# A change to a kernel

A Trainium2 kernel in raw Bass. Each change is traced through the code before it is run; then its result is given, and at the end why.

## The inputs

From the reference program:

~~~python
D_MODEL = 1024
BATCH = 1
SEQ = 512
DEPTH = 2
GROUP_WIDTH = D_MODEL // 4
HEAD_DIM = 64
N_HEADS_A = GROUP_WIDTH // HEAD_DIM
DIFF_DH = HEAD_DIM // 2
N_HEADS_B = GROUP_WIDTH // HEAD_DIM
CONV_CH = GROUP_WIDTH
CONV_GROUPS = 4
CONV_K = 31
N_HEADS_D = GROUP_WIDTH // HEAD_DIM
DILATED_CFG = ((128, 1), (512, 4), (2048, 16))
GRID_W = 64
NA_KH_MAX = 8
NA_KW = 16
ROPE_THETA = 10000.0
Q_BLOCK = 128
N_GROUPS = 4
EXPERTS_PER_GROUP = 8
N_EXPERTS = N_GROUPS * EXPERTS_PER_GROUP
TOP_K_INNER = 2
D_EXPERT = D_MODEL // 2
MOE_BLOCK = 256
EPS = 1e-6
NEG_INF = -1e30
W_A = 3 * N_HEADS_A * HEAD_DIM
W_B = 3 * N_HEADS_B * HEAD_DIM
W_C = 2 * CONV_CH
W_D = 3 * N_HEADS_D * HEAD_DIM
P_IN = W_A + W_B + W_C + W_D
kernel_name = "hybrid_parallel_mixer_hmoe_block"
F32 = jnp.float32
_drawn_inputs = setup_inputs
def setup_inputs(seed: int = 0) -> dict:
    key = jax.random.key(seed)
    ks = jax.random.split(key, 24)
    L, D = DEPTH, D_MODEL
    nrm = lambda k, shp, sc: jax.random.normal(k, shp, F32) * sc
    return {
        "x": nrm(ks[0], (BATCH, SEQ, D), 1.0),
        "c": nrm(ks[1], (BATCH, D), 1.0),
        "w_ada": nrm(ks[2], (L, D, 6 * D), 0.5 * D ** -0.5),
        "b_ada": nrm(ks[3], (L, 6 * D), 0.01),
        "g_norm1": 1.0 + nrm(ks[4], (L, D), 0.05),
        "g_norm2": 1.0 + nrm(ks[5], (L, D), 0.05),
        "w_in": nrm(ks[6], (L, D, P_IN), D ** -0.5),
        "diff_lambda": nrm(ks[7], (L, 4, DIFF_DH), 0.1),
        "diff_subln": 1.0 + nrm(ks[8], (L, 2 * DIFF_DH), 0.05),
        "na_rpb": nrm(ks[9], (L, N_HEADS_B, 2 * NA_KH_MAX - 1, 2 * NA_KW - 1), 0.05),
        "conv_dw": nrm(ks[10], (L, CONV_K, CONV_CH), CONV_K ** -0.5),
        "conv_b": nrm(ks[11], (L, CONV_CH), 0.01),
        "conv_norm_g": 1.0 + nrm(ks[12], (L, CONV_CH), 0.05),
        "conv_norm_b": nrm(ks[13], (L, CONV_CH), 0.01),
        "w_out": nrm(ks[14], (L, D, D), D ** -0.5),
        "w_router_group": nrm(ks[15], (L, D, N_GROUPS), D ** -0.5),
        "w_router_expert": nrm(ks[16], (L, N_GROUPS, D, EXPERTS_PER_GROUP), D ** -0.5),
        "w_exp_gate": nrm(ks[17], (L, N_EXPERTS, D, D_EXPERT), D ** -0.5),
        "w_exp_up": nrm(ks[18], (L, N_EXPERTS, D, D_EXPERT), D ** -0.5),
        "w_exp_down": nrm(ks[19], (L, N_EXPERTS, D_EXPERT, D), D_EXPERT ** -0.5),
        "g_final": 1.0 + nrm(ks[20], (D,), 0.05),
    }
def setup_inputs(seed=0):
    import zlib
    import numpy as np
    out = dict(_drawn_inputs(seed))
    spreads = {}
    factors = {'b_ada': 3.309,
     'g_norm1': 3.564,
     'diff_lambda': 6.464,
     'diff_subln': 4.313,
     'na_rpb': 8.0,
     'conv_b': 8.0,
     'conv_norm_g': 5.059,
     'conv_norm_b': 24.344}
    for name, (base, spread) in spreads.items():
        noise = np.random.default_rng([zlib.crc32(name.encode()), seed]).standard_normal(out[name].shape)
        drawn = base * np.exp(spread * noise) if base else spread * noise
        out[name] = jnp.asarray(drawn.astype(out[name].dtype))
    for name, factor in factors.items():
        out[name] = (out[name] * factor).astype(out[name].dtype)
    return out
~~~

## The kernel

This version passes the check below. Parts that the changes do not touch are left out, as marked.

~~~python
import itertools
from contextlib import ExitStack
import concourse.bass as bass
from concourse import mybir
ALU = mybir.AluOpType
ACT = mybir.ActivationFunctionType
AX_X = mybir.AxisListType.X
F32 = mybir.dt.float32
I32 = mybir.dt.int32
U32 = mybir.dt.uint32
P = 128
D, S, DEPTH = 1024, 512, 2
TT = S // P
KD = D // P
NMOD = 6
GW = D // 4
HD = 64
DIFF = HD // 2
NH = GW // HD
P_IN = 3 * GW * 3 + 2 * GW
TAPS = 31
HALO = TAPS // 2
GRID_W, GRID_H, NA_W = 64, S // 64, 16
RPB_H, RPB_W = 15, 31
NG, EPG = 4, 8
NE = NG * EPG
DE = D // 2
KE = DE // P
NLOG = NG + NE
EPS = 1e-6
NEG = -1e30
HALF = P // 2
# ... lines 33 to 36 left out
WIN_COLS = [(8 * GW, 512), (6 * GW, 512), (10 * GW, 256), (0, 512), (2 * GW, 256), (3 * GW, 512), (5 * GW, 256)]
ADA_STEPS = [1, 9, 12, 29]
NORM1_UNITS = 4
GROUPS = "DAB"
# ... lines 41 to 47 stand in the diff
    C_AT[_k] = _n
    _n += _w
NCONST = _n
UNITS = [(g, hp, t, h) for g in GROUPS for hp in range(2) for t in range(TT) for h in (range(2) if g == "A" else [None])]
NU = len(UNITS)
# ... lines 53 to 60 left out
MEAN_STEP = NU + 1
MOD_LAG = 2
# ... lines 63 to 68 stand in the diff
    return [u for u in turned_at(step - 1) if UNITS[u][3] != 0]
BOTH_CLOSE = TURN_STEP[LAST_U["A"]] + 1
# ... lines 71 to 92 left out
        order += [("exp", l, n) for n in range(3 * NE)]
    return order
# ... lines 95 to 101 stand in the diff
    return sum((ORDER[n][0] == "exp") == expert for n in AT[POS[unit] % SLOTS:POS[unit] + 1:SLOTS])
NMAP = 2 * NU
def view(t, offset, dims):
    return bass.AP(t.tensor if isinstance(t, bass.AP) else t, offset, dims)
# ... lines 106 to 115 left out
        assert key not in at
# ... lines 117 to 190 left out
def program(nc, a):
    bank_of = plan_banks()
    ctx = ExitStack()
    with ctx:
        def sb(name, shape, dt=F32):
            return ctx.enter_context(nc.sbuf_tensor(name, shape, dt))
        def sem(name):
            return ctx.enter_context(nc.semaphore(name))
        def dram(name, shape, dt=F32):
            return nc.dram_tensor(name, shape, dt, kind="Internal").ap()
        xn2_d = [dram(f"xn2_d{l}", (S, D)) for l in range(DEPTH)]
# ... lines 202 to 207 stand in the diff
        yT = hT
        arena = sb("arena", [P, 9216])
        xs = arena[:, 0:TT * D].rearrange("p (t d) -> p t d", t=TT)
        qkT = {g: arena[:, 2048 * i:2048 * i + 2048].rearrange("p (f s) -> p f s", f=4) for i, g in enumerate(GROUPS)}
# ... lines 212 to 220 left out
        masks = sb("masks", [P, 2, S])
# ... lines 222 to 228 left out
        tmp = sb("tmp", [P, 2, S])
        lower = [probs[:, 2 * k:2 * k + 2, :].rearrange("p a s -> p (a s)") for k in range(2)] \
            + [probsT[:, :, :, :].rearrange("p a t q -> p (a t q)"), tmp[:, :, :].rearrange("p a s -> p (a s)")]
        yrow = [(lower[t], arena[:, (4 + t) * D:(5 + t) * D]) for t in range(TT)]
        rT = sb("rT", [P, 2, P])
        early_sum = [arena[:, 4096 + 512 * i:4096 + 512 * i + 512] for i in range(4)]
        cst = sb("cst", [P, NCONST])
# ... lines 236 to 257 stand in the diff
        shifted = arena[:, 4096 + KD * NLOG:4096 + 2 * KD * NLOG].rearrange("p (k e) -> p k e", k=KD)
        shift_sum = arena[:, 4096 + 2 * KD * NLOG:4096 + 2 * KD * NLOG + NLOG]
        shift_row = arena[:, 4096 + 2 * KD * NLOG + NLOG:4096 + 2 * KD * NLOG + 2 * NLOG]
        lg = z[:, 0, HALO:HALO + TT * NLOG].rearrange("p (t e) -> p t e", t=TT)
# ... lines 262 to 268 left out
        sums = prob[3][:, 0:TT * NE + NE].rearrange("p (t e) -> p t e", t=TT + 1)
        rkc = prob[1][:, 256:256 + TT * NE + NE]
        rk = rkc[:, 0:TT * NE].rearrange("p (t e) -> p t e", t=TT)
# ... lines 272 to 278 stand in the diff
        ahead_up = [probs[:, k, :] for k in range(4)] + [probsT[:, k].rearrange("p a q -> p (a q)") for k in range(2)] \
            + [tmp[:, k, :] for k in range(2)]
        ahead = [[hT[:, k, :] for k in range(KD)], ahead_up]
        dil = masks[:, :, :].rearrange("p a s -> p (a s)")[:, 0:2 * S - P]
        list_parts = prob[3][:, 0:P]
        lst = masks[:, 0, 0:P].bitcast(I32)
        gidx = masks[:, 0, P:2 * P].bitcast(I32)
        empty = masks[:, 0, 2 * P:3 * P]
        gcolumn = sb("gcolumn", [P, 1], I32)
        scolumn = sb("scolumn", [P, 1], I32)
# ... lines 289 to 301 stand in the diff
        early_ready = sem("early_sum_ready")
# ... lines 303 to 331 left out
        over_w = [sem(f"over_weights{l}") for l in range(DEPTH)]
        over_xg = [sem(f"over_tokens{l}") for l in range(DEPTH)]
        over_pe = [sem(f"over_pe{l}") for l in range(DEPTH)]
        over_act = [sem(f"over_act{l}") for l in range(DEPTH)]
        over_dve = [sem(f"over_dve{l}") for l in range(DEPTH)]
        over_out = [sem(f"over_rows{l}") for l in range(DEPTH)]
        x_done = sem("x_done")
# ... lines 339 to 345 stand in the diff
            return bank(key).rearrange("p (a s) -> p a s", a=4)
        def fills(ins, key):
            ins.then_inc(filled[bank_of[key][0]], 1)
        def drains(ins, key):
            ins.then_inc(drained[bank_of[key][0]], 1)
        def await_filled(eng, key):
            eng.wait_ge(filled[bank_of[key][0]], bank_of[key][1] + 1)
# ... lines 353 to 357 left out
        def slot(unit):
            return ring[:, POS[unit] % SLOTS, :, :]
# ... lines 360 to 373 left out
        def await_unit_probs(eng, l, u):
            if u < 2:
                await_filled(eng, (l, "qkT", "B", TT - 1))
            elif u == FIRST_U["A"] + 2:
                await_filled(eng, (l, "o", PAIR_OF[LAST_U["D"]]))
# ... lines 379 to 406 left out
        def expert_bank(l, b):
            return bank_of[(l, "exp", b)][1]
        HE = NE // 2
        def route(dve, link, ada_turned, mod_out, l):
            dve.memset(sums[:, 0, :], 0.0)
            link(dve.memset(hots5[:, TT * NE:], 0.0))
            for t in range(TT):
# ... lines 414 to 416 left out
                ins = dve.scalar_tensor_tensor(lg[:, t, :], bank(key)[:, NLOG * t:NLOG * t + NLOG], rstd[:, t:t + 1], shift_row,
# ... lines 418 to 430 left out
            dve.tensor_tensor(r3(diff), gl, spread(gmax, NG), ALU.subtract).then_inc(rin_ready, 1)
            link(dve.tensor_tensor(r3(eq), gl, spread(gmax, NG), ALU.is_equal))
            link(dve.tensor_tensor(r3(eq), r3(eq), view(cst, C_AT["first"], [[NCONST, P], [0, TT], [1, NG]]), ALU.mult))
# ... lines 434 to 453 left out
            iota = view(cst, C_AT["iota"], [[NCONST, P], [0, TT], [1, NE]])
# ... lines 455 to 459 left out
            for t in range(1, TT):
                ins = dve.tensor_tensor(sums[:, t + 1, :], sums[:, t, :], hots[:, t, :], ALU.add)
# ... lines 462 to 476 left out
                return dve.tensor_tensor(slot_hot, view(cst, C_AT["iota"], [[NCONST, P], [0, 2 * TT], [1, P]]),
                                         view(z, 340, [[W, P], [1, 2 * TT], [0, P]]), ALU.is_equal)
# ... lines 479 to 483 left out
            link(dve.tensor_tensor(widef[:, 0:NE], widef[:, 0:NE], C["bit"][0:1, :], ALU.mult))
# ... lines 485 to 495 left out
            link(dve.tensor_tensor(beq.rearrange("p (n b) -> p n b", b=NBLK), view(cst, C_AT["iota"], [[NCONST, P], [0, 2 * TT], [1, NBLK]]),
                                   view(z, 348, [[W, P], [1, 2 * TT], [0, NBLK]]), ALU.is_equal))
# ... lines 498 to 536 left out
        def experts_dve(dve, l):
# ... lines 538 to 556 left out
            def expert_rows(e, it, j):
                def body(w):
# ... lines 559 to 563 left out
                    dve.tensor_tensor(yexp[j][0:w, 512:D], ps[P - w:P, 6, :], gate[0:w, 1, 512:D], ALU.mult).then_inc(drained[6], 1)
# ... lines 565 to 599 left out
        def _(sp):
            def await_slot_free(unit):
                if POS[unit] >= SLOTS:
                    old = AT[POS[unit] - SLOTS]
                    key = last_use(old)
                    if key:
                        await_filled(sp, key)
                    else:
# ... lines 608 to 610 left out
                        sp.wait_ge(filled[b], expert_bank(lo, b) + e + 1)
            def await_half_used(unit):
                _, lo, e3 = ORDER[AT[POS[unit] - SLOTS]]
                e, c = divmod(e3, 3)
                sp.wait_ge(down_half if c == 2 else gate_up_half, NE * lo + e + 1)
            def load(unit, dst, src):
                await_slot_free(unit)
                sp.dma_start(dst, src).then_inc(slot_in[POS[unit] % SLOTS], 16)
# ... lines 619 to 625 left out
            sp.dma_start(ca[:, :], a["c"].rearrange("b (p k) -> (b p) k", k=KD)).then_inc(consts_in, 16)
            sp.dma_start(cst[:, :], a["consts"]).then_inc(consts_in, 16)
            for u in range(NORM1_UNITS):
                load_ada(0, u)
                if u == 1:
                    sp.dma_start(x[:, :, :], a["x"].rearrange("b (t p) d -> p (b t) d", p=P)).then_inc(x_in, 16)
            def load_rows(l):
                with on_overflow(sp, l):
                    sp.wait_ge(over_out[l], 16 * NE * (NBLK - 1))
                for j in range(2):
                    sp.wait_ge(yrow_out[j], 16 * HE * (l + 1))
                yv = yexp_d[l].rearrange("(k t p) d -> t k p d", k=2, p=P)
                for t in range(0, TT, 2):
                    sp.dma_start(yrow[t][1], yv[t, 1]).then_inc(yrow_in[t], 16)
            for l in range(DEPTH):
                for n, (c0, w) in enumerate(WIN_COLS):
                    unit = UNIT["win", l, n]
                    if l and n == 2:
                        load_rows(l - 1)
                        sp.wait_ge(yrow_in[TT - 2], 16 * l)
                        sp.wait_ge(yrow_in[TT - 1], 16 * l)
# ... lines 647 to 657 left out
                w3 = [a[name][l].rearrange("(i j) (p k) n -> i j p (k n)", j=2, p=P)
                      for name in ("w_exp_gate", "w_exp_up", "w_exp_down")]
                def first_expert_unit(n):
                    j, c = divmod(n, 3)
                    unit = UNIT["exp", l, n]
# ... lines 663 to 668 stand in the diff
                for h in range(2):
                    sp.dma_start(hT[:, 4 * h:4 * h + 4, :].rearrange("p k n -> p (k n)"), w3[0][1, 0][:, 2048 * h:2048 * h + 2048])\
                        .then_inc(ahead_in[0][h], 16)
                for n in range(4, 6):
                    first_expert_unit(n)
                sp.wait_ge(slots_ready, 2 * l + 2)
                if not ADA_NEXT[l]:
                    sp.wait_ge(xg_in[0], 16 * (l * HE + 1))
                sp.dma_start(probs[:, :, :].rearrange("p k n -> p (k n)"), w3[1][1, 0][:, 0:2048]).then_inc(ahead_in[1][0], 16)
                for m, u in ADA_NEXT[l][-1:]:
# ... lines 679 to 685 stand in the diff
                    await_slot_free(unit)
                    load_half(unit, 1, w3[c][n // 6, n // 3 % 2])
                def expert_unit(it, j, c):
                    unit, b = UNIT["exp", l, 18 + 3 * j] + c, (0, 1, 6)[c]
                    sp.wait_ge(down_half if c == 2 else gate_up_half, 2 * it + (NE * l + j - 1))
                    load_half(unit, 0, w3[c][it, j])
                    sp.wait_ge(filled[b], 2 * it + (expert_bank(l, b) + j - 1))
# ... lines 693 to 699 left out
                with on_overflow(sp, l):
                    sp.wait_ge(filled[6], expert_bank(l, 6) + NE)
                    sp.wait_ge(filled[1], expert_bank(l, 1) + NE)
                    flat = [a[name][l].rearrange("e (p k) n -> e p (k n)", p=P) for name in ("w_exp_gate", "w_exp_up", "w_exp_down")]
                    with sp.Fori(0, NBLK - 1) as b, sp.Fori(0, NE) as e:
                        sp.wait_ge(over_xg[l], 16 * NE * b + 16 * e + 16)
                        for c in range(3):
                            sp.dma_start(ring[:, c, :, :].rearrange("p k n -> p (k n)"), flat[c][e]).then_inc(over_w[l], 16)
                    sp.wait_ge(over_pe[l], 4 * NE * (NBLK - 1))
            load_rows(DEPTH - 1)
            for t in range(TT):
                sp.wait_ge(fin_ready, t + 1)
                sp.dma_start(a["out"].rearrange("b (t p) d -> t p (b d)", p=P)[t], x[:, t, :]).then_inc(out_done, 16)
            sp.wait_ge(out_done, 16 * TT)
        @block.gpsimd
        def _(pool):
# ... lines 716 to 722 left out
            pool.memset(z[:, :, HALO + S:], 0.0).then_inc(halo_ready, 1)
            for l in range(DEPTH):
# ... lines 725 to 727 left out
                    await_unit(pool, NORM1_UNITS - 1)
                for n in range(2):
# ... lines 730 to 747 stand in the diff
                rows_b = RPB_H - 1
                await_filled(pool, (l, "v", "B", TT - 1))
                for f in range(2):
                    pool.wait_ge(conv_silu, 2 * l + f + 1)
                    pool.tensor_copy(yT[:, FIRST_F["C"] + f, :], z[:, f, HALO:HALO + S]).then_inc(conv_ready, 1)
# ... lines 753 to 767 left out
                for t in range(TT - 1):
                    for n in range(2):
                        await_drained(pool, (l, "out", t, n))
                        xh = x[:, t, 512 * n:512 * n + 512]
                        pool.tensor_tensor(xh, xh, tmp[:, n, :], ALU.add).then_inc(mixed, 1)
                if l == DEPTH - 1:
                    for n in range(2):
                        await_drained(pool, (l, "out", TT - 1, n))
                    pool.dma_start(gate[:, 0, :], view(a["g_final"], 0, [[0, P], [1, D]])).then_inc(gfin_in, 16)
# ... lines 777 to 780 left out
                def gather(e):
                    def body(w):
                        if e == 0:
                            pool.wait_ge(gidx_ready, l + 1)
                        if e >= 2:
                            pool.wait_ge(filled[4], expert_bank(l, 4) + e - 1)
# ... lines 787 to 790 left out
                def scatter(e):
                    def body(w):
                        pool.wait_ge(drained[5], expert_bank(l, 5) + e + 1)
                        pool.wait_ge(drained[6], expert_bank(l, 6) + e + 1)
# ... lines 795 to 805 left out
                with on_overflow(pool, l):
                    for j in range(2):
                        pool.wait_ge(yrow_out[j], 16 * HE * (l + 1))
# ... lines 809 to 821 left out
        def _(pe):
            ident = C["ident"]
# ... lines 824 to 840 left out
            def ada(l, u):
                key, unit = (l, "ada", u), UNIT["ada", l, u]
                await_unit(pe, unit)
                await_free(pe, key)
# ... lines 845 to 851 stand in the diff
                key = (l, "mod", u)
# ... lines 853 to 859 stand in the diff
                    picked = tmp[:, part, :].rearrange("p (h k r) -> p h k r", h=2, k=KD)
                    for h in range(2):
                        q0 = p0 + 32 * h
                        last = pe.matmul(bank(key)[q0:q0 + 32, 0:KD], C["fold32"], picked[:, h, :, 0],
                                         start=True, stop=True, tile_position=(0, q0))
# ... lines 865 to 878 stand in the diff
                mod(0, u, u)
# ... lines 880 to 884 left out
            for l in range(DEPTH):
# ... lines 886 to 905 left out
                def group_norm(stage):
                    for f in range(2):
# ... lines 908 to 913 left out
                        src = conv[f] if stage == 0 else tmp[:, f, :]
                        fills(pe.matmul(bank(key), C["groupmean"], src, start=True, stop=True), key)
                def early_rows(i):
                    m, u = ADA_EARLY[l][i]
# ... lines 918 to 924 stand in the diff
                    for t in range(TT):
                        if g != "D" and t % 2 == 0:
# ... lines 927 to 951 left out
                def scores(u):
# ... lines 953 to 957 left out
                    for c in range(2):
                        key = (l, "score", u, c)
                        p0, n = (HD * h + DIFF * c, DIFF) if g == "A" else (HD * c, HD)
# ... lines 961 to 1015 left out
                for i in range(NSTEP):
# ... lines 1017 to 1027 left out
                    if i == NU:
                        await_drained(pe, (l, "o", PAIR_OF[LAST_U["D"]]))
# ... lines 1030 to 1052 left out
                pe.wait_ge(table_in, 16 * N_TABLES * (l + 1))
                for t in range(TT + 2):
                    if t < TT:
                        for n in range(2):
                            out_part(t, n, K_A if t < 2 else K_OUT)
                    if t == 0:
# ... lines 1059 to 1065 stand in the diff
                        logits(t - 2)
                half = NORM1_UNITS // 2
# ... lines 1068 to 1071 left out
                    idle_products(5, 1)
                key = (l, "rank")
# ... lines 1074 to 1080 stand in the diff
                if not ADA_NEXT[l]:
                    idle_products(2, 1)
# ... lines 1083 to 1109 left out
                def turn_tokens(e, it, j):
                    pe.wait_ge(xg_in[j], 16 * it + 16 * (l * HE + 1))
                    for half in range(2):
                        b = 3 + half
                        await_bank_free(b, e)
                        for q in range(4):
                            k = 4 * half + q
                            last = pe.transpose(bank_e(b).rearrange("p (a s) -> p a s", a=4)[:, q, :], xg[j][:, k:D:KD], ident)
                        last.then_inc(filled[b], 1)
                def weights_of(e, it, j, c):
                    return UNIT["exp", l, 3 * (e if isinstance(e, int) else 4 + j) + c]
# ... lines 1121 to 1134 stand in the diff
                            last = [pe.matmul(outs[c][HALF * c:HALF * c + HALF, :], lhs(k)[:, 0:HALF], rhs(c, k),
                                              start=(k == 0), stop=(k == n - 1), tile_position=(0, HALF * c)) for c in range(2)]
                        if k == n // 2 - 1:
                            last[1].then_inc(half_used, 1)
                    return last
                def gate_up(e, it, j):
                    own = isinstance(e, int) and e == AHEAD
                    units = [] if own else [weights_of(e, it, j, c) for c in range(2)]
                    weights = ahead if own else [[slot(unit)[:, k, :] for k in range(KD)] for unit in units]
                    def body(w):
                        pe.wait_ge(drained[3], at(3, e) + 1)
                        pe.wait_ge(drained[4], at(4, e) + 1)
# ... lines 1147 to 1153 stand in the diff
                def turn_hidden(e, j):
                    pe.wait_ge(drained[1], at(1, e) + 1)
                    await_bank_free(2, e)
                    for c in range(KE):
# ... lines 1158 to 1171 stand in the diff
                words = wide_words(pe, l)
                turn_tokens(0, 0, 0)
# ... lines 1174 to 1177 left out
                def two_experts(it):
                    turn_hidden(2 * it, 0)
                    down(2 * it, it, 0)
                    gate_up(2 * it + 1, it, 1)
                    turn_tokens(2 * it + 2, it + 1, 0)
                    turn_hidden(2 * it + 1, 1)
                    down(2 * it + 1, it, 1)
                    gate_up(2 * it + 2, it + 1, 0)
                    turn_tokens(2 * it + 3, it + 1, 1)
                two_experts(0)
                with pe.Fori(1, HE - 1) as it:
                    two_experts(it)
                turn_hidden(NE - 2, 0)
                gate_up(NE - 1, HE - 1, 1)
                down(NE - 2, HE - 1, 0)
                turn_hidden(NE - 1, 1)
                down(NE - 1, HE - 1, 1)
# ... lines 1195 to 1216 left out
        def _(act):
            act.dma_start(modb[:, :, :], a["b_ada"].rearrange("l (v p k) -> p (l v) k", v=NMOD, k=KD)).then_inc(ada_in, 16)
# ... lines 1219 to 1221 left out
            act.activation(csil[:, :], ca[:, :], ACT.Silu).then_inc(silu_ready, 1)
            def root_mean_square(t, before):
                s = ssum[:, t:t + 1]
                act.activation(xs[:, t, :], x[:, t, :], ACT.Square, accum_out=s).then_inc(sq_summed, 1)
                act.wait_ge(sq_summed, before + 1)
                act.activation(s, s, ACT.Sqrt, scale=1.0 / D, bias=C["eps"]).then_inc(sq_ready, 1)
# ... lines 1228 to 1245 left out
            def ada_out(l, u, part):
                await_filled(act, (l, "ada", u))
                drains(act.activation(tmp[:, part, :], bank((l, "ada", u)), ACT.Copy, scale=1 / 32), (l, "ada", u))
            def combine(l):
                yv = yexp_d[l].rearrange("(k t p) d -> t k p d", k=2, p=P)
                act.activation(spare[:, 0:1], C["eps"], ACT.Sqrt)
                act.wait_ge(yrow_out[0], 16 * HE * (l + 1))
                act.wait_ge(yrow_out[1], 16 * (HE * (l + 1) - 1))
                for t in range(TT):
                    act.dma_start(yrow[t][0], yv[t, 0]).then_inc(lower_in[t], 16)
                act.wait_ge(yrow_out[1], 16 * HE * (l + 1))
# ... lines 1257 to 1265 left out
            for l in range(DEPTH):
# ... lines 1267 to 1344 left out
                for i in range(NSTEP + 1):
# ... lines 1346 to 1358 left out
                    if i == MEAN_STEP + 1:
                        for f in range(2):
                            key = (l, "meanA", f)
                            await_filled(act, key)
                            drains(act.activation(sqA[:, f, :], bank(key), ACT.Sqrt, bias=C["eps"]), key)
# ... lines 1364 to 1379 left out
                def expert_tokens(e, j):
                    act.wait_ge(filled[3], at(3, e) + 1)
                    if not isinstance(e, int) or e >= 2:
                        act.wait_ge(filled[1], at(1, e) - 1)
# ... lines 1384 to 1387 left out
                def expert_silu(e, j):
                    act.wait_ge(filled[0], at(0, e) + 1)
# ... lines 1390 to 1392 left out
                def expert_hidden(e, j):
                    act.wait_ge(filled[2], at(2, e) + 1)
                    if not isinstance(e, int) or e >= 2:
                        act.wait_ge(filled[6], at(6, e) - 1)
# ... lines 1397 to 1431 left out
        def _(dve):
            chain = [0]
            def link(ins):
                chain[0] += 1
                ins.then_inc(dve_chain, 1)
# ... lines 1437 to 1444 stand in the diff
                    r = rstd[:, t:t + 1]
                    link(dve.reciprocal(r, ssum[:, t:t + 1]))
                    if l == DEPTH:
# ... lines 1448 to 1490 left out
            for l in range(DEPTH):
# ... lines 1492 to 1501 left out
                taps = iter([(f, k) for k in range(TAPS) for f in range(2)])
                def tap(count):
                    for f, k in itertools.islice(taps, count):
# ... lines 1505 to 1508 left out
                        ins = dve.scalar_tensor_tensor(conv[f], z[:, f, k:k + S], w, conv[f], ALU.mult, ALU.add)
# ... lines 1510 to 1513 left out
                def centre(f):
# ... lines 1515 to 1519 left out
                    dve.tensor_tensor(tmp[:, f, :], zc, zc, ALU.mult).then_inc(stat_ready, 1)
                def deviate(f):
# ... lines 1522 to 1524 left out
                    dve.tensor_tensor(zc, zc, tmp[:, f, :], ALU.mult).then_inc(norm_ready, 1)
                def gate_inputs():
                    dve.wait_ge(params_in, 16 * N_PARAMS * (l + 1))
# ... lines 1528 to 1531 left out
                    for f in range(2):
# ... lines 1533 to 1535 left out
                        drains(dve.tensor_tensor(z[:, f, HALO:HALO + S], bank(key), tmp[:, f, :], ALU.mult), key)
# ... lines 1537 to 1543 left out
                def early_product(i):
# ... lines 1545 to 1548 left out
                    for k in range(1, KD):
                        ins = dve.scalar_tensor_tensor(acc, slot(unit)[:, k, :], csil[:, k:k + 1], acc, ALU.mult, ALU.add)
# ... lines 1551 to 1599 left out
                def maxima(u):
# ... lines 1601 to 1610 left out
                    for h in range(2):
# ... lines 1612 to 1614 left out
                        else:
                            first = (RPB_H - 1) * GRID_W * h + (GRID_H - 2 - 2 * t) * GRID_W
                            table = bias_t[hp][:, first:first + S]
                        await_filled(dve, key)
                        drains(dve.tensor_tensor_reduce(unit_probs(u)[h][:, :], bank(key), table, -HD ** -0.5, 3.0e38, ALU.add, ALU.min,
# ... lines 1620 to 1622 left out
                def sums_inverted(u):
                    dve.wait_ge(exp_ready, NEXPS * l + exps_before(u) + 2)
                    dve.reciprocal(rinv[:, 2 * u:2 * u + 2], lsum[:, 2 * u:2 * u + 2]).then_inc(rinv_ready, 1)
                def mix(u):
# ... lines 1627 to 1631 left out
                    p0, p1 = unit_probs(u)
                    dve.scalar_tensor_tensor(p0[:, :], p1[:, :], coef[:, 0:1], p0[:, :], ALU.mult, ALU.add).then_inc(mix_ready, 1)
# ... lines 1634 to 1680 left out
                dve.tensor_tensor(router, wr[:, :, :], columns(3), ALU.mult).then_inc(router_ready, 1)
                link(dve.tensor_tensor(shifted, wr[:, :, :], columns(2), ALU.mult))
                dve.tensor_reduce(shift_sum, shifted.rearrange("p k e -> p e k"), AX_X, ALU.add).then_inc(router_ready, 1)
                for t in range(TT + 1):
                    if t < TT:
                        for n in range(2):
# ... lines 1687 to 1690 left out
                            drains(dve.tensor_tensor(tmp[:, n, :], bank(key), gate[:, 0, 512 * n:512 * n + 512], ALU.mult), key)
                            if t == TT - 1:
                                await_drained(dve, key)
                                xh = x[:, t, 512 * n:512 * n + 512]
                                dve.tensor_tensor(xh, xh, tmp[:, n, :], ALU.add).then_inc(mixed_last, 1)
                    if t == 0:
                        key = (l, "router_shift")
                        await_filled(dve, key)
                        drains(dve.tensor_copy(shift_row, bank(key)[:, 0:NLOG]), key)
# ... lines 1700 to 1708 left out
                for t in range(TT):
# ... lines 1710 to 1714 left out
                    if l + 1 < DEPTH and t >= 2:
                        modulate(l + 1, [t - 2])
# ... lines 1717 to 1732 stand in the diff
    out["first"] = np.tile(np.arange(NG, 0, -1), (P, 1))
    for g, w in (("A", DIFF), ("D", HD)):
        inv = np.float32(10000.0) ** (-np.arange(0, w, 2, dtype=np.float32) / np.float32(w))
# ... lines 1736 to 1748 left out
    count = sum(((rel % dil == 0) & (np.abs(rel) <= win // (2 * dil) * dil)).astype(int)
                for win, dil in ((128, 1), (512, 4), (2048, 16)))
    dil = np.where(count > 0, HD ** 0.5 * np.log(np.maximum(count, 1)), NEG).astype(np.float32)
    return table, dil
def kernel(**inputs):
# ... lines 1754 to 1762 stand in the diff
    arrays["consts"], arrays["dilation"] = shape_constants()
    aps = {n: nc.dram_tensor(f"in_{n}", v.shape, mybir.dt.from_np(v.dtype), kind="ExternalInput").ap()
           for n, v in arrays.items()}
# ... lines 1766 to 1769 left out
~~~

## The check

Each version is built for the chip and then run in the instruction-level simulator with its race detector on. The run must end, and the outputs must be finite and agree with the reference within bounds. A version can fail by a data race, a semaphore race, a deadlock, NaN or inf, wrong values, a read of memory that it has not written, or a refusal by the build. The simulator fills memory that was never written with NaN and refuses most reads of bytes that still belong to an earlier tile.

## Change 1, to the kernel above

~~~diff
--- before.py
+++ after.py
@@ -41,7 +41,7 @@
 FIRST_F = {"A": 0, "B": 2, "C": 4, "D": 6}
 NO_SLOT = 4096
 SUBLN_INIT = [0.8 - 0.6 * 2.718281828459045 ** (-0.3 * i) for i in range(DEPTH)]
-CONSTS = {"ident": 128, "before": 128, "groupmean": 128, "ones": 128, "iota": P, "ids": 2 * TT, "bit": NE, "first": NG,
+CONSTS = {"ident": 128, "before": 128, "groupmean": 128, "ones": 1, "iota": P, "ids": 2 * TT, "bit": NE, "first": NG,
           "fold32": 32, "cosA": TT * DIFF, "sinA": TT * DIFF, "cosD": TT * HD, "sinD": TT * HD, "colmask": GRID_W, "eps": 1}
 C_AT, _n = {}, 0
 for _k, _w in CONSTS.items():
@@ -63,6 +63,7 @@
 K_EARLY, K_B, K_A = [4, 5, 6, 7], [2, 3], [0, 1]
 K_OUT = K_EARLY + K_B + K_A
 TAPS_FIRST, TAPS_QK = 16, 5
+NSMALL = 2 * TAPS + 7
 def turned_at(step):
     return [u for u in range(NU) if TURN_STEP[u] == step]
 def closed_at(step):
@@ -95,7 +96,7 @@
 ORDER = unit_order()
 UNIT = {key: n for n, key in enumerate(ORDER)}
 AHEAD = 2
-AHEAD_N = [3 * AHEAD, 3 * AHEAD + 1]
+AHEAD_N = [3 * AHEAD, 3 * AHEAD + 1, 3 * AHEAD + 2]
 AT = [n for n, key in enumerate(ORDER) if not (key[0] == "exp" and key[2] in AHEAD_N)]
 POS = {n: p for p, n in enumerate(AT)}
 def uses(unit, expert):
@@ -202,6 +203,7 @@
         yexp_d = [dram(f"yexp_d{l}", (2 * S, D)) for l in range(DEPTH)]
         ps = ctx.enter_context(nc.psum_tensor("ps", [P, 8, 512], F32))
         ring = sb("ring", [P, SLOTS, KD, 512])
+        home = sb("home", [P, KD, 512])
         x = sb("x", [P, TT, D])
         gate = sb("gate", [P, 2, D])
         hT = sb("hT", [P, KD, S])
@@ -236,22 +238,24 @@
         C = {k: cst[:, C_AT[k]:C_AT[k] + w] for k, w in CONSTS.items()}
         ca = sb("ca", [P, KD])
         csil = sb("csil", [P, KD])
-        ca_rep = sb("ca_rep", [P, KD, 32])
+        ones = view(cst, C_AT["ones"], [[NCONST, P], [0, P]])
         modb = sb("modb", [P, DEPTH * NMOD, KD])
         gcol = sb("gcol", [P, 2, DEPTH, KD])
         modc = sb("modc", [P, 4, KD])
         lamrow = probT[0][:, 0, :]
         lam = probT[0][:, 1, 0:2 * DIFF]
         neglam = sb("neglam", [P, 4])
-        subg = sb("subg", [P, 1])
-        convw = sb("convw", [P, 2, TAPS])
-        convp = sb("convp", [P, 3, 2])
+        small = sb("small", [P, NSMALL])
+        convw = small[:, 0:2 * TAPS].rearrange("p (f k) -> p f k", f=2)
+        convp = small[:, 2 * TAPS:2 * TAPS + 6].rearrange("p (n f) -> p n f", f=2)
+        subg = small[:, 2 * TAPS + 6:NSMALL]
         ssum = sb("ssum", [P, TT])
         rstd = sb("rstd", [P, TT])
         coef = sb("coef", [P, 1])
         spare = sb("spare", [P, 5])
-        negm = sb("negm", [P, NMAP])
-        lsum = sb("lsum", [P, NMAP])
+        flat_masks = masks[:, :, :].rearrange("p a s -> p (a s)")
+        negm = flat_masks[:, 2 * S - P:2 * S - P + NMAP]
+        lsum = flat_masks[:, 2 * S - P + NMAP:2 * S]
         rinv = sb("rinv", [P, NMAP])
         wr = sb("wr", [P, KD, NLOG])
         router = arena[:, 4096:4096 + KD * NLOG].rearrange("p (k e) -> p k e", k=KD)
@@ -272,7 +276,7 @@
         hotr = prob[2][:, 0:2 * TT * NE].rearrange("p (k t e) -> p k t e", k=2, t=TT)
         over = sb("over", [P, DEPTH], I32)
         wide = [sb(f"wide{l}", [1, 2], I32) for l in range(DEPTH)]
-        widef = sb("widef", [1, NE + 2])
+        widef = z[0:1, 1, 320:320 + NE + 2]
         gates = sb("gates", [P, 2, TT])
         slot_hot = arena[:, 6144:7168].rearrange("p (n r) -> p n r", r=P)
         slot_val = arena[:, 7168:8192].rearrange("p (n r) -> p n r", r=P)
@@ -289,13 +293,14 @@
         slot_in = [sem(f"slot_in{s}") for s in range(SLOTS)]
         half_in = [[sem(f"slot_half{h}_in{s}") for s in range(SLOTS)] for h in range(2)]
         ahead_in = [[sem(f"ahead{c}_half{h}_in") for h in range(2)] for c in range(2)]
+        home_in = [sem(f"home_half{h}_in") for h in range(2)]
         gate_up_half, down_half = sem("gate_up_half_used"), sem("down_half_used")
         filled = [sem(f"bank_filled{b}") for b in range(8)]
         drained = [sem(f"bank_drained{b}") for b in range(8)]
         consts_in, x_in = sem("consts_in"), sem("x_in")
         params_in = sem("params_in")
         table_in = sem("table_in")
-        silu_ready, ca_ready = sem("silu_ready"), sem("ca_ready")
+        silu_ready = sem("silu_ready")
         dve_chain, pool_chain = sem("dve_chain"), sem("pool_chain")
         ada_in = sem("ada_in")
         mod_ready = sem("mod_ready")
@@ -339,7 +344,7 @@
         rin_lam, rexp_lam = sem("lambda_in"), sem("lambda_exp")
         gfin_in = sem("gfin_in")
         fin_ready, out_done = sem("fin_ready"), sem("out_done")
-        N_PARAMS, N_TABLES = 7, 9
+        N_PARAMS, N_TABLES = 4, 2
         def bank(key):
             return ps[:, bank_of[key][0], :]
         def bank4(key):
@@ -663,6 +668,11 @@
                     await_slot_free(unit)
                     for h in range(2):
                         load_half(unit, h, w3[c][0, j])
+                if l:
+                    sp.wait_ge(filled[6], expert_bank(l - 1, 6) + AHEAD + 1)
+                for h in range(2):
+                    sp.dma_start(home[:, :, :].rearrange("p k n -> p (k n)")[:, 2048 * h:2048 * h + 2048],
+                                 w3[2][1, 0][:, 2048 * h:2048 * h + 2048]).then_inc(home_in[h], 16)
                 for n in range(4):
                     first_expert_unit(n)
                 await_filled(sp, (l, "last_logits"))
@@ -679,7 +689,7 @@
                     await_filled(sp, (m, "mod", u))
                 sp.dma_start(probsT[:, :, :, :].rearrange("p k a n -> p (k a n)"), w3[1][1, 0][:, 2048:3072]).then_inc(ahead_in[1][1], 16)
                 sp.dma_start(tmp[:, :, :].rearrange("p k n -> p (k n)"), w3[1][1, 0][:, 3072:4096]).then_inc(ahead_in[1][1], 16)
-                for n in range(3 * AHEAD + 2, 18):
+                for n in range(3 * AHEAD + 3, 18):
                     unit, c = UNIT["exp", l, n], n % 3
                     await_half_used(unit)
                     load_half(unit, 0, w3[c][n // 6, n // 3 % 2])
@@ -730,18 +740,8 @@
                     row = (3 * n + 2) * D
                     pool.dma_start(gate[:, n, :], view(a["b_ada"], l * NMOD * D + row, [[0, P], [1, D]])).then_inc(params_in, 16)
                 pool.dma_start(lamrow, view(a["diff_lambda"], l * 4 * DIFF, [[0, P], [1, 4 * DIFF]])).then_inc(params_in, 16)
-                for h in range(2):
-                    pool.dma_start(subg[HD * h:HD * h + HD, :], view(a["diff_subln"], l * HD, [[1, HD], [1, 1]]),
-                                   allow_slow_non_contiguous=True).then_inc(params_in, 16)
-                for f in range(2):
-                    pool.dma_start(convw[:, f, :], a["conv_dw"][l, P * f:P * f + P, :])\
-                        .then_inc(params_in, 16)
-                for n, name in enumerate(("conv_b", "conv_norm_g", "conv_norm_b")):
-                    pool.dma_start(convp[:, n, :], view(a[name], l * GW, [[1, P], [P, 2]]), allow_slow_non_contiguous=True).then_inc(table_in, 16)
-                pool.dma_start(wr[:, :, 0:NG], a["w_router_group"][l].rearrange("(p k) g -> p k g", k=KD)).then_inc(table_in, 16)
-                for g in range(NG):
-                    pool.dma_start(wr[:, :, NG + EPG * g:NG + EPG * g + EPG],
-                                   a["w_router_expert"][l, g].rearrange("(p k) e -> p k e", k=KD)).then_inc(table_in, 16)
+                pool.dma_start(small[:, :], a["small"][l]).then_inc(params_in, 16)
+                pool.dma_start(wr[:, :, :].rearrange("p k e -> p (k e)"), a["router"][l]).then_inc(table_in, 16)
                 pool.dma_start(dil[:, :], a["dilation"]).then_inc(table_in, 16)
                 pool.wait_ge(params_in, 16 * N_PARAMS * (l + 1))
                 pool.wait_ge(table_in, 16 * N_TABLES * (l + 1))
@@ -845,7 +845,7 @@
                 for r in range(2):
                     for q in range(4):
                         k = 4 * r + q
-                        last = pe.matmul(bank(key)[32 * q:32 * q + 32, :], ca_rep[:, k, :], slot(unit)[:, k, :],
+                        last = pe.matmul(bank(key)[32 * q:32 * q + 32, :], view(csil, k, [[KD, P], [0, 32]]), slot(unit)[:, k, :],
                                          start=(r == 0), stop=(r == 1), tile_position=(0, 32 * q))
                 fills(last, key)
             def mod(l, u, part):
@@ -853,7 +853,7 @@
                 await_drained(pe, (l, "ada", u))
                 await_free(pe, key)
                 if u // 2 % 3 == 2:
-                    fills(pe.matmul(bank(key), C["ones"], tmp[:, part, :], start=True, stop=True), key)
+                    fills(pe.matmul(bank(key), ones, tmp[:, part, :], start=True, stop=True), key)
                     return
                 p0 = HALF * (u % 2)
                 if turned_columns(l, u):
@@ -865,14 +865,14 @@
                     fills(last, key)
                     return
                 for k in range(KD):
-                    last = pe.matmul(bank(key)[p0:p0 + HALF, k:k + 1], tmp[:, part, k:512:KD], C["ones"][:, 0:1],
+                    last = pe.matmul(bank(key)[p0:p0 + HALF, k:k + 1], tmp[:, part, k:512:KD], C["ones"],
                                      start=True, stop=True, tile_position=(0, p0))
                 fills(last, key)
             def idle_products(n, b):
                 for _ in range(n):
                     pe.matmul(ps[:, b, :], ident, cst[:, 0:512], start=True, stop=True)
             pe.wait_ge(consts_in, 32)
-            pe.wait_ge(ca_ready, 1)
+            pe.wait_ge(silu_ready, 1)
             for u in range(2):
                 ada(0, u)
             for u in range(2):
@@ -918,7 +918,7 @@
                     key = (m, "mod", u)
                     pe.wait_ge(early_ready, len(ADA_EARLY[l]) * l + i + 1)
                     await_free(pe, key)
-                    fills(pe.matmul(bank(key), C["ones"], early_sum[i], start=True, stop=True), key)
+                    fills(pe.matmul(bank(key), ones, early_sum[i], start=True, stop=True), key)
                 for gi_, g in enumerate(GROUPS):
                     unit = UNIT["win", l, 1 + 2 * gi_ if gi_ else 0]
                     await_unit(pe, unit)
@@ -1059,7 +1059,7 @@
                         key = (l, "router_shift")
                         pe.wait_ge(router_ready, 2 * (l + 1))
                         await_free(pe, key)
-                        fills(pe.matmul(bank(key)[:, 0:NLOG], C["ones"], shift_sum, start=True, stop=True), key)
+                        fills(pe.matmul(bank(key)[:, 0:NLOG], ones, shift_sum, start=True, stop=True), key)
                     if 1 <= t <= TT:
                         transposed_x(l, 2, [t - 1])
                     if 2 <= t < TT + 2:
@@ -1074,7 +1074,7 @@
                 pe.wait_ge(hots_ready, l + 1)
                 await_free(pe, key)
                 n = TT * NE + NE
-                pe.matmul(bank(key)[:, 0:n], C["ones"], sums.rearrange("p t e -> p (t e)"), start=True, stop=False)
+                pe.matmul(bank(key)[:, 0:n], ones, sums.rearrange("p t e -> p (t e)"), start=True, stop=False)
                 fills(pe.matmul(bank(key)[:, 0:n], C["before"], hots5, start=False, stop=True), key)
                 for n, (m, u) in enumerate(ADA_NEXT[l][:half]):
                     mod(m, u, n)
@@ -1121,14 +1121,13 @@
                 def await_half(it, unit, h):
                     first = ORDER[unit][2] // 6
                     pe.wait_ge(half_in[h][POS[unit] % SLOTS], 16 * it + 16 * (uses(unit, True) - first))
-                def pair(w, outs, lhs, rhs, n, it, units, half_used):
+                def pair(w, outs, lhs, rhs, n, it, units, half_used, homes):
                     for k in range(n):
                         if k % (n // 2) == 0:
                             for unit in units:
                                 await_half(it, unit, 2 * k // n)
-                            if not units:
-                                for c in range(2):
-                                    pe.wait_ge(ahead_in[c][2 * k // n], (32 if c and k else 16) * (l + 1))
+                            for arrived, count in homes:
+                                pe.wait_ge(arrived[2 * k // n], (count if k else 16) * (l + 1))
                         if w == P:
                             last = [pe.matmul(outs[c], lhs(k), rhs(c, k), start=(k == 0), stop=(k == n - 1)) for c in range(2)]
                         else:
@@ -1147,7 +1146,8 @@
                         for c in range(2):
                             await_bank_free(c, e)
                         ends = pair(w, [bank_e(0), bank_e(1)], lambda k: xgT[j][:, k, :],
-                                    lambda c, k: weights[c][k], KD, it, units, gate_up_half)
+                                    lambda c, k: weights[c][k], KD, it, units, gate_up_half,
+                                    [(ahead_in[0], 16), (ahead_in[1], 32)] if own else [])
                         for c in range(2):
                             ends[c].then_inc(filled[c], 1)
                     by_width(pe, words, it, j, body)
@@ -1158,14 +1158,16 @@
                         last = pe.transpose(ps[:, 2, P * c:P * c + P], hid[j][:, c:DE:KE], ident)
                     last.then_inc(filled[2], 1)
                 def down(e, it, j):
-                    unit = weights_of(e, it, j, 2)
-                    wdn = slot(unit).rearrange("p k n -> p (k n)").rearrange("p (c n) -> p c n", c=KE)
+                    own = isinstance(e, int) and e == AHEAD
+                    units = [] if own else [weights_of(e, it, j, 2)]
+                    wdn = (home[:, :, :] if own else slot(units[0])).rearrange("p k n -> p (k n)").rearrange("p (c n) -> p c n", c=KE)
                     def body(w):
                         pe.wait_ge(drained[2], at(2, e) + 1)
                         for n in range(2):
                             await_bank_free(5 + n, e)
                         ends = pair(w, [bank_e(5), bank_e(6)], lambda k: hidT[j][:, k, :],
-                                    lambda c, k: wdn[:, k, 512 * c:512 * c + 512], KE, it, [unit], down_half)
+                                    lambda c, k: wdn[:, k, 512 * c:512 * c + 512], KE, it, units, down_half,
+                                    [(home_in, 16)] if own else [])
                         for c in range(2):
                             ends[c].then_inc(filled[5 + c], 1)
                     by_width(pe, words, it, j, body)
@@ -1437,8 +1439,6 @@
                 dve.wait_ge(dve_chain, chain[0])
             dve.wait_ge(consts_in, 32)
             dve.wait_ge(silu_ready, 1)
-            dve.tensor_tensor(ca_rep[:, :, :], view(cst, C_AT["ones"], [[NCONST, P], [0, KD], [1, 32]]),
-                              view(csil, 0, [[KD, P], [1, KD], [0, 32]]), ALU.mult).then_inc(ca_ready, 1)
             def normalise(l, which, tiles=range(TT)):
                 for t in tiles:
                     dve.wait_ge(sq_ready, TT * (2 * l + which - 1) + t + 1)
@@ -1717,16 +1717,24 @@
                 normalise(l + 1, 1, [TT - 1])
                 if l + 1 < DEPTH:
                     modulate(l + 1, [TT - 2, TT - 1])
-_INS = ["x", "c", "na_rpb", "w_ada", "b_ada", "g_norm1", "g_norm2", "w_in", "diff_lambda", "diff_subln", "conv_dw", "conv_b",
-        "conv_norm_g", "conv_norm_b", "w_out", "w_router_group", "w_router_expert", "w_exp_gate", "w_exp_up",
+_INS = ["x", "c", "na_rpb", "w_ada", "b_ada", "g_norm1", "g_norm2", "w_in", "diff_lambda", "w_out", "w_exp_gate", "w_exp_up",
         "w_exp_down", "g_final"]
+def packed(inputs):
+    import numpy as np
+    taps = np.moveaxis(inputs["conv_dw"], 1, 2).reshape(DEPTH, 2, P, TAPS).transpose(0, 2, 1, 3).reshape(DEPTH, P, 2 * TAPS)
+    rows = np.stack([inputs[k].reshape(DEPTH, 2, P) for k in ("conv_b", "conv_norm_g", "conv_norm_b")], 1)
+    gains = np.tile(inputs["diff_subln"], (1, 2)).reshape(DEPTH, P, 1)
+    small = np.concatenate([taps, rows.transpose(0, 3, 1, 2).reshape(DEPTH, P, 6), gains], 2)
+    experts = np.moveaxis(inputs["w_router_expert"], 1, 2).reshape(DEPTH, D, NE)
+    router = np.concatenate([inputs["w_router_group"], experts], 2).reshape(DEPTH, P, KD * NLOG)
+    return np.ascontiguousarray(small), np.ascontiguousarray(router)
 def shape_constants():
     import numpy as np
     out = {}
     out["ident"] = np.eye(P)
     out["before"] = np.triu(np.ones((P, P)), 1)
     out["groupmean"] = np.kron(np.eye(2), np.ones((HD, HD)) / HD)
-    out["ones"] = np.ones((P, P))
+    out["ones"] = np.ones((P, 1))
     out["iota"] = np.tile(np.arange(P), (P, 1))
     out["ids"] = np.arange(2 * TT)[None] * P + np.arange(P)[:, None] + 1
     out["bit"] = np.tile(2.0 ** (np.arange(NE) // 2), (P, 1))
@@ -1754,9 +1762,9 @@
     import numpy as np
     import concourse.bacc as bacc
     from concourse.bass_utils import run_bass_kernel_spmd
-    nc = bacc.Bacc("TRN2", target_bir_lowering=False, num_devices=1)
+    nc = bacc.Bacc("TRN2", target_bir_lowering=False, num_devices=1, dynamic_dma_scratch_size=2048)
     arrays = {n: np.ascontiguousarray(inputs[n]) for n in _INS}
-    arrays["conv_dw"] = np.ascontiguousarray(np.transpose(arrays["conv_dw"], (0, 2, 1)))
+    arrays["small"], arrays["router"] = packed({k: np.asarray(v) for k, v in inputs.items()})
     col = np.arange(GRID_W)
     dc = np.clip(col[None] - col[:, None], -(RPB_W // 2), RPB_W // 2) + RPB_W // 2
     arrays["rpb"] = np.ascontiguousarray(np.moveaxis(arrays.pop("na_rpb")[..., dc], 2, 3)).reshape(DEPTH, NH, GRID_W, RPB_H * GRID_W)
~~~

### Trace

1. The hunks in order.
 - `CONSTS["ones"]` shrinks from 128 columns to 1. `NSMALL = 2*TAPS + 7` is 69.
 - `AHEAD_N` gains `3*AHEAD + 2`, so unit 8 (down weights of expert 2) leaves `AT`.
 - SBUF: `home` is added and `ca_rep` removed. `ones` becomes a zero-step view. `small` packs `convw`, `convp` and `subg`. `negm` and `lsum` move into the tail of `masks`, `widef` into `z`.
 - Semaphores: `home_in` is added, `ca_ready` removed. `N_PARAMS` goes 7 to 4, `N_TABLES` 9 to 2.
 - SP: two loads into `home`; the middle load loop starts at n = 9.
 - Pool: packed parameter loads.
 - PE: broadcast stationary operands, a `homes` argument of `pair`, `own` in `down`.
 - Host: `packed`, and a 2048-byte DMA scratch.

2. Space. `home` adds 8·512·4 = 16384 bytes per partition. If the scratch was the 16 KiB carveout the Trainium skill's SBUF page gives, it returns 14336. `ca_rep` returns 1024, `ones` 508, `negm` and `lsum` 512, `widef` 136. `small` is 276 bytes against 4 + 248 + 24. The net is about -132 bytes, so fitting before implies fitting now.

3. Parameters. `taps` runs (L,256,31), (L,2,128,31), (L,128,2,31), matching columns `(f k)` 0..61. `rows` becomes (L,128,3,2), columns 62..67. `gains` is column 68. The counts are two `gate` rows, `lamrow` and `small`, four in all; router and dilation make two. `convp` now counts on `params_in`; `gate_inputs` on DVE waits `16 * N_PARAMS * (l + 1)`. The `convp` reads themselves are left out. The router is (p k) rows with 36 columns, matching `wr`. These counts close.

4. Aliases. NU is 8 + 16 + 8 = 32 and NMAP 64, so `negm` is columns 896..959 and `lsum` 960..1023, while `dil` stops at 896. `lst`, `gidx` and `empty` stay below 384. `widef` is plane 1 of `z`, columns 320..353; `lg` is plane 0, columns 15..158. Other users of `z` plane 1 in the left-out router lines are not visible, so this one is only partly settled.

5. Broadcast operands. `ones` and `view(csil, k, [[KD, P], [0, 32]])` serve as stationary operands: dim 0 steps one row and the later step is 0, an element step along the partition. `csil` is written by ACT before `silu_ready` reaches 1, and PE waits for that. `C["ones"]` as a one-column moving operand fits its column. The values equal those of `ca_rep`. This closes.

6. Who reads `home`? In `down`, `own = isinstance(e, int) and e == AHEAD`, with AHEAD 2. The calls of `down` by hand: `two_experts(0)` gives `down(0, 0, 0)` and `down(1, 0, 1)`. Next comes `with pe.Fori(1, HE - 1) as it: two_experts(it)`, whose first trip gives `down(2 * it, it, 0)` for expert 2. After the loop come `down(NE - 2, ...)` and `down(NE - 1, ...)`, experts 30 and 31.
 So the literal values of `e` are 0, 1, 30 and 31. Expert 2 goes through the loop, where `it` is a loop register; `weights_of` makes the same int-or-not distinction. `gate_up` differs: its call for expert 2 is `gate_up(2 * it + 2, it + 1, 0)` inside `two_experts(0)`, a literal 2. Therefore `own` is never true in `down`, and `home` is never read.

7. Which slot does `down` read for expert 2? `weights_of` returns `UNIT["exp", l, 3 * (4 + 0) + 2]`, unit 14. SLOTS is not printed; `expert_unit` reuses unit 18's place after expert 4 (unit 12), which makes the period 6. Before the change, units 8 and 14 were six positions apart in `AT`, so unit 14's slot held expert 2's down weights on trip 1.
 Now units 6, 7 and 8 are all out. With unit 0 at relative position 0, units 0..5 take 0..5, 9..11 take 6..8, 12..14 take 9..11 and 15..17 take 12..14. Unit 14 is at 11, the same slot as unit 5, expert 1's down weights. Unit 8 is loaded into no slot.
 For expert 3 the loop names units 15..17, at 12..14, sharing slots with units 9..11, which hold expert 3. Only expert 2's down is displaced.

8. Does the wait hold PE back? `await_half` waits `16 * it + 16 * (uses(unit, True) - first)`. For layer 0, unit 14 has uses = 2 (units 5 and 14) and first = 14 // 6 = 2, so at it = 1 the threshold is 16. Unit 5's load already brought `half_in` of that slot to 16. The wait passes at once, without unit 14's arrival.

9. Is the overwrite ordered with that read? SP loads n = 14 in the loop from `3 * AHEAD + 3`. `await_half_used` takes `AT[POS[14] - 6]`, unit 5, so e = 1 and c = 2, and waits `down_half` for 0 + 1 + 1 = 2. Experts 0 and 1 give those two increments at the middle of their `down`. SP then writes expert 4's half 0 into the slot that `down` of expert 2 reads on trip 1. No printed wait makes that DMA follow expert 2's read (its `down_half` increment is the third), and PE's threshold of 16 does not make the read follow the DMA. Half 1 must wait for more of the slot's use in left-out lines; half 0 alone suffices.

10. Could an unseen wait order the pair? PE's side, `down` and `pair`, is printed around its wait and matmuls, and SP's wait and half-0 load are printed. PE's bank waits concern PSUM, not this slot. In either order the data is also wrong: expert 1's or expert 4's down weights instead of expert 2's.

11. Weighing. The packing, the broadcasts and the space sum hold where printed. The fault is structural in the first loop trip: the DMA write of unit 14 and PE's read of its slot are unordered. Wrong values follow too, but the race detector is expected to meet the unordered pair during the run, before outputs are compared. The forecast is a data race on the weight ring.

Verdict before the run: it fails with a data race (chance of passing: 4 in 100).

### Result

The version failed with a data race.

~~~text
RaceCondition: Single-core race (core 0)
READ(ring) without proper synchronization with prior op WRITE(ring) that updates slot_half0_in0 to 32, but this READ only waited on slot_half0_in0 >= 16. The prior op is SDMA packets on HWDGE queue of SP (qSPDynamicHW) engines 0,1,2,3,4,5,6,7,8,9,10,11,12,13,14,15 (#57 on engine 0).
Prior Instruction I-148 :  SP DMACopy wait:S[down_half_used]>=2 out=[dt.float32@ring_set:[[24576, 128], [1, 2048]]] in=[dt.float32@in_w_exp_down_set+2097152:[[4096, 128], [1, 2048]]] queue=qSPDynamicHW mode=Copy oob_is_err=True cce_op=AluOpType.bypass single_packet=False ant_dge_precooked=True  update:S[slot_half0_in0]+=16
Current Instruction I-4149 :  PE Matmult wait:S[slot_half0_in0]>=R[PE_tmp_4146] out=[dt.float32@ps_set+2560:[[4096, 64], [1, 512]]] in=[dt.float32@ring_set:[[24576, 128], [1, 512]], dt.float32@arena_set+8192:[[9216, 128], [1, 64]]] start_tensor_calc=True stop_tensor_calc=False tile_size=(128, 64) tile_position=(0, 0) 
~~~

## Trying a fix

Steps 6 to 9 found this: I-148 writes unit 14's first half after down_half_used 2, and I-4149 reads slot 0 with slot_half0_in0 >= 16, inside the loop. Expert 2's down call needs a literal 2; running the trip of it = 1 outside the loop supplies it and makes PE read home.

~~~diff
--- before.py
+++ after.py
@@ -1188,5 +1188,6 @@
                     turn_tokens(2 * it + 3, it + 1, 1)
                 two_experts(0)
-                with pe.Fori(1, HE - 1) as it:
+                two_experts(1)
+                with pe.Fori(2, HE - 1) as it:
                     two_experts(it)
                 turn_hidden(NE - 2, 0)
~~~

down(2, 1, 0) now waits on home_in and reads home, and still gives down_half its third increment. Expert 3 takes unit 9 with threshold 32, the same as the loop form through unit 15; expert 4 takes unit 12 with 32 too. From expert 4 on, slots and counts agree with the loop's. Risks are the left-out helpers at, await_bank_free and by_width with literal 3 to 5, and the aliases in layer 1. Both look small. Chance of passing: 88 in 100.

The patched version passed the check.

The run confirms the repair in the simulator only; the patched version was not run on a chip. The patch cures the fault, since PE now reads the loaded `home`. It gives up one loop trip, which becomes straight-line code, and nothing of the change. The threshold of 32 is layer 0's. The forecast leaned on the left-out `at`, `await_bank_free` and `by_width`; the pass showed no fault in them.

## Why change 1 failed

The deciding rule is in the code and message: a read and a DMA write of the same bytes need one order. A wait gives it, directly or through other engines' increments: the read waits for the count that the write raises, or, where a matmul reads, the write waits for an increment on that matmul or on a later one. Here PE waited for 16, which unit 5's load had already given, and SP waited for 2 on `down_half`, which experts 0 and 1 had already given. Before the change, with layer 0's counts, unit 8 held the place before unit 14 in the ring: SP waited for 3 on `down_half` and PE for 32, so the write followed expert 2's read.

On a chip the output would be wrong, by inference: expert 2 would get expert 1's or expert 4's down weights (not run).

The trace in hindsight. The forecast was right, and by the real cause: steps 6 to 9 decided it. One sentence of step 9 is false: half 1's wait is not in left-out lines. The call `await_slot_free(unit)` is printed just before `load_half(unit, 1, w3[c][n // 6, n // 3 % 2])`, and so is its `sp.wait_ge(filled[b], expert_bank(lo, b) + e + 1)`; only three lines inside it are left out. Half 0 alone sufficed, so the forecast does not rest on it. Step 7 inferred the period of six because SLOTS is not printed; the `ring` row confirms it, 24576 / 4096. The space sum of step 2, −132 bytes, recounts correctly, given a 16 KiB earlier scratch that is not printed. Step 4 left plane 1 of `z` partly open. The patched version keeps `widef` there, and its pass shows no race on it in the simulator. Step 10's wrong weights were not observed, since the race ended the run first.

To carry over. When one unit is moved out of a rotating weight ring into its own buffer, check that the test selecting that buffer is true at the call that really runs, since a loop register is not a Python int, and recount which load the old slot and threshold now mean.
